# A change to a kernel

A Trainium2 kernel in raw Bass. Each change is traced through the code before it is run; then its result is given, and at the end why.

## The inputs

From the reference program:

~~~python
D_MODEL = 1024
BATCH = 1
SEQ = 1024
DEPTH = 2
CHUNK = 64
N_MIXERS = 2
EPS = 1e-6
A_HEADS = 16
A_HEAD_DIM = 64
A_Q_RANK = 256
A_KV_RANK = 128
IDX_HEADS = 8
IDX_DIM = 64
TOPK_MAX = 256
Q_BLOCK = 128
A_PROJ = A_Q_RANK + A_KV_RANK + IDX_DIM + IDX_HEADS
B_HEAD = 64
B_HEADS = D_MODEL // B_HEAD
DECAY_RANK = 64
AAA_RANK = 64
GATE_RANK = 128
GN_EPS = 64e-5
D_FF = 2816
CONV_W = 3
N_A = (DEPTH + 1) // 2
N_B = DEPTH // 2
kernel_name = 'hybrid_dsa_rwkv7_convffn_adaln'
_drawn_inputs = setup_inputs
def setup_inputs(seed: int = 0) -> dict:
    key = jax.random.key(seed)
    ks = iter(jax.random.split(key, 48))
    f32 = jnp.float32
    D = D_MODEL
    H, dh, C = A_HEADS, A_HEAD_DIM, A_KV_RANK
    def nrm(shape, scale):
        return jax.random.normal(next(ks), shape, f32) * scale
    def gain(shape):
        return 1.0 + nrm(shape, 0.05)
    return {
        'x': nrm((BATCH, SEQ, D), 1.0),
        'c': nrm((BATCH, D), 1.0),
        'ada_w': nrm((DEPTH, D, 6 * D), 0.5 * D ** -0.5),
        'ada_b': nrm((DEPTH, 6 * D), 0.02),
        'norm_mix': gain((DEPTH, D)),
        'norm_ffn': gain((DEPTH, D)),
        'norm_final': gain((D,)),
        'a_w_in': nrm((N_A, D, A_PROJ), D ** -0.5),
        'a_q_norm': gain((N_A, A_Q_RANK)),
        'a_kv_norm': gain((N_A, C)),
        'a_kidx_g': gain((N_A, IDX_DIM)),
        'a_kidx_b': nrm((N_A, IDX_DIM), 0.02),
        'a_w_uq': nrm((N_A, A_Q_RANK, H * dh), A_Q_RANK ** -0.5),
        'a_w_qi': nrm((N_A, A_Q_RANK, IDX_HEADS * IDX_DIM), A_Q_RANK ** -0.5),
        'a_w_uk': nrm((N_A, H, C, dh), C ** -0.5),
        'a_w_uv': nrm((N_A, H, C, dh), C ** -0.5),
        'a_w_o': nrm((N_A, H * dh, D), (H * dh) ** -0.5),
        'b_mu': jax.random.uniform(next(ks), (N_B, 6, D), f32),
        'b_w_r': nrm((N_B, D, D), D ** -0.5),
        'b_w_k': nrm((N_B, D, D), D ** -0.5),
        'b_w_v': nrm((N_B, D, D), D ** -0.5),
        'b_w_o': nrm((N_B, D, D), D ** -0.5),
        'b_w0': nrm((N_B, D), 0.5),
        'b_w1': nrm((N_B, D, DECAY_RANK), D ** -0.5),
        'b_w2': nrm((N_B, DECAY_RANK, D), 0.5 * DECAY_RANK ** -0.5),
        'b_a0': nrm((N_B, D), 0.1),
        'b_a1': nrm((N_B, D, AAA_RANK), D ** -0.5),
        'b_a2': nrm((N_B, AAA_RANK, D), 0.5 * AAA_RANK ** -0.5),
        'b_g1': nrm((N_B, D, GATE_RANK), D ** -0.5),
        'b_g2': nrm((N_B, GATE_RANK, D), GATE_RANK ** -0.5),
        'b_k_k': 0.85 + nrm((N_B, D), 0.05),
        'b_k_a': gain((N_B, D)),
        'b_r_k': nrm((N_B, B_HEADS, B_HEAD), 0.1),
        'b_gn_g': gain((N_B, D)),
        'b_gn_b': nrm((N_B, D), 0.02),
        'f_w_up': nrm((DEPTH, D, 2 * D_FF), D ** -0.5),
        'f_conv_w': nrm((DEPTH, CONV_W, 2 * D_FF), 0.6),
        'f_conv_b': nrm((DEPTH, 2 * D_FF), 0.02),
        'f_w_down': nrm((DEPTH, D_FF, D), D_FF ** -0.5),
    }
def setup_inputs(seed=0):
    import zlib
    import numpy as np
    out = dict(_drawn_inputs(seed))
    spreads = {}
    factors = {'a_q_norm': 2.908,
     'a_kv_norm': 6.264,
     'a_kidx_b': 5.265,
     'b_w1': 4.368,
     'b_w2': 4.084,
     'b_a0': 5.909,
     'b_k_k': 200.0,
     'b_k_a': 5.175,
     'b_gn_g': 27.645,
     'b_gn_b': 38.073,
     'f_conv_b': 6.689,
     'norm_ffn': 4.375}
    for name, (base, spread) in spreads.items():
        noise = np.random.default_rng([zlib.crc32(name.encode()), seed]).standard_normal(out[name].shape)
        drawn = base * np.exp(spread * noise) if base else spread * noise
        out[name] = __import__('jax').numpy.asarray(drawn.astype(out[name].dtype))
    for name, factor in factors.items():
        out[name] = (out[name] * factor).astype(out[name].dtype)
    return out
~~~

## The kernel

This version passes the check below. Parts that the changes do not touch are left out, as marked.

~~~python
from collections import namedtuple
from contextlib import ExitStack
import concourse.bass as bass
from concourse import mybir
F32 = mybir.dt.float32
F32R = mybir.dt.float32r
U8 = mybir.dt.uint8
I32 = mybir.dt.int32
I16 = mybir.dt.int16
BF16 = mybir.dt.bfloat16
ACT = mybir.ActivationFunctionType
ALU = mybir.AluOpType
AX_X = mybir.AxisListType.X
P = 128
S = 1024
D = 1024
KT = D // P
TT = S // P
HALF = 512
NH = S // HALF
PAIRS = KT
CHUNK = 64
# ... lines 23 to 46 left out
def param_columns():
    col, at, rows = {}, 0, []
# ... lines 49 to 59 left out
def alloc(k, stack):
    nc = k.nc
    k.sb = lambda name, shape, dt=F32: stack.enter_context(nc.sbuf_tensor(name, shape, dt))
    k.sem = lambda name: stack.enter_context(nc.semaphore(name))
# ... lines 64 to 70 left out
    k.ps = [stack.enter_context(nc.psum_tensor(f"ps{i}", [P, S], F32)) for i in range(4)]
    k.w_raw = [k.sb(f"w_raw{i}", [P, KT, P]) for i in range(2)]
    k.w_hi = [k.sb(f"w_hi{i}", [P, KT, P], F32R) for i in range(2)]
    k.w_lo = [k.sb(f"w_lo{i}", [P, KT, P], F32R) for i in range(2)]
    k.w_mu = k.sb("w_mu", [P, KT // 2, P])
# ... lines 76 to 79 left out
    k.w_used = k.sem("w_used")
    k.stage_done = k.sem("stage_done")
    k.stages = 0
    k.blocks = k.hi_extra = 0
    k.landed = [0, 0]
    k.parts = {"pe": [], "act": [], "dve": [], "pool": [], "sp": []}
    k.norms = k.norm_lo = k.norm_hi = k.norm_acc = k.norm_t = 0
    k.nm = {n: k.sem("nm_" + n) for n in
            ("scale", "sq", "acc", "sum", "ms", "root", "rinv", "bcast", "t", "hi", "lo")}
def mod_col(layer, which, t=0):
    return layer * 48 + which * KT + t
def stage_end(k):
    k.stages += 1
    n = 3 * k.stages
    for name in ("pe", "act", "dve"):
        def barrier(eng, n=n):
            eng.drain().then_inc(k.stage_done, 1)
            eng.wait_ge(k.stage_done, n)
        k.parts[name].append(barrier)
    return n
def passes3(pe, out, w_hi, w_lo, x_hi, x_lo, first, last):
    pe.matmul(out, w_hi, x_hi, start=first, stop=False)
    pe.matmul(out, w_hi, x_lo, start=False, stop=False)
    return pe.matmul(out, w_lo, x_hi, start=False, stop=last)
def split_block(k, pool, s, kts, b, hi0):
    for n, tiles in enumerate((slice(0, kts // 2), slice(kts // 2, kts))):
        raw, hi = k.w_raw[s][:, tiles, :], k.w_hi[s][:, tiles, :]
        one = k.ones[:, 0:1].unsqueeze(2).to_broadcast([P, kts // 2, P])
        pool.tensor_tensor(hi, raw, one, ALU.mult).then_inc(k.w_hi_done, 1)
# ... lines 109 to 115 stand in the diff
            if extra:
                extra(sp, i, n)
            sp.wait_ge(k.w_split, i * count + (b0 + n + 1))
            sp.dma_start(k.w_raw[n % 2][:, 0:kts, :], source(i)).then_inc(k.w_landed[n % 2], 16)
# ... lines 120 to 125 stand in the diff
    def sp_part(sp):
        if trips is None:
            load(sp, 0)
        else:
            with sp.Fori(0, trips) as i:
                load(sp, i)
    def pool_part(pool):
        if trips is None:
            split(pool, 0)
        else:
            with pool.Fori(0, trips) as i:
                split(pool, i)
    k.parts["sp"].append(sp_part)
    k.parts["pool"].append(pool_part)
    total = count * (trips or 1)
    k.blocks += total
    for s in range(2):
        k.landed[s] += 8 * total
    return b0
def stream_weights(k, count, source):
    return stream_loop(k, count // 2, [(lambda i, s=s: source(i, s), KT) for s in range(2)])
def stream_pieces(k, blocks):
    b0, landed, hi0 = k.blocks, list(k.landed), k.hi_extra
    waits = []
    for n, pieces in enumerate(blocks):
        landed[n % 2] += 16 * len(pieces)
        waits.append(landed[n % 2])
    def sp_part(sp):
        for n, pieces in enumerate(blocks):
            sp.wait_ge(k.w_split, b0 + n + 1)
            for c0, c1, src in pieces:
                sp.dma_start(k.w_raw[n % 2][:, :, c0:c1], src).then_inc(k.w_landed[n % 2], 16)
    def pool_part(pool):
        for n in range(len(blocks)):
            pool.wait_ge(k.w_landed[n % 2], waits[n])
            pool.wait_ge(k.w_used, b0 + n + 1)
# ... lines 162 to 167 left out
def block_done(k, eng, b):
    eng.wait_ge(k.w_used, b + 3)
def wait_split(k, pe, b, kt=None, kts=KT):
    if kt == 0:
        pe.wait_ge(k.w_half, b + 1)
    elif kt is None or kt == kts // 2:
        pe.wait_ge(k.w_split, b + 3)
def setup_stage(k, a):
# ... lines 176 to 178 left out
    def sem(name):
        owned.append(sems.enter_context(nc.semaphore(name)))
        return owned[-1]
    with ExitStack() as st:
        sb = lambda name, shape, dt=F32: st.enter_context(nc.sbuf_tensor(name, shape, dt))
# ... lines 184 to 187 left out
        nsq = [sb(f"nsq{i}", [P, S]) for i in range(2)]
# ... lines 189 to 237 left out
    def pe_part(pe):
        pe.sem_inc(k.w_used, 2)
# ... lines 240 to 242 left out
        for i, (at, rows) in enumerate(PTILES):
# ... lines 244 to 257 left out
        for kt in range(KT):
# ... lines 259 to 265 left out
    def act_part(act):
        n = 0
        for i, tile in enumerate(PARAM_ROWS):
            at = 0
            for name, rows in tile:
# ... lines 271 to 274 left out
                elif name.startswith("kidx"):
                    src = a.a_kidx_g if name == "kidx_g" else a.a_kidx_b
# ... lines 277 to 291 left out
        for kt in range(KT):
# ... lines 293 to 297 left out
        for i, (at, rows) in enumerate(PTILES):
# ... lines 299 to 372 left out
def norm_stage(k, gain, layer=None, which=None, hi=None, lo=None, plain=None, keep=None, t=None):
# ... lines 374 to 382 left out
    halves = 1 if modulated else 2
# ... lines 384 to 410 left out
    def dve_part(dve):
# ... lines 412 to 428 left out
        for half in range(halves):
            cols = slice(half * (S // halves), (half + 1) * (S // halves))
# ... lines 431 to 447 left out
def ffn_stage(k, a, layer):
# ... lines 449 to 454 left out
        sb = lambda name, shape, dt=F32: st.enter_context(nc.sbuf_tensor(f"{name}_{layer}", shape, dt))
# ... lines 456 to 465 left out
        before = 3 * k.stages
# ... lines 467 to 482 left out
    UPS = 2 * FF_TILES
# ... lines 484 to 517 left out
    b0 = stream_loop(k, None, [(lambda i, n=n: up_block(0, 0, n), KT) for n in range(UPS)], first_loads)
# ... lines 519 to 529 left out
    def pe_up(pe, T, O, b, first=False, mod=None):
        if first:
# ... lines 532 to 534 left out
            for kt in range(KT):
                pe.wait_ge(k.nm["lo"], norm0 + kt + 1)
                for n in range(2):
                    wait_split(k, pe, b + n, kt)
                    for half in range(NH):
                        cols = slice(half * HALF, (half + 1) * HALF)
# ... lines 541 to 544 left out
        for n in range(2 if first else 0, UPS):
# ... lines 546 to 553 left out
            for kt in range(KT):
                wait_split(k, pe, b + n, kt)
                for half in range(NH):
                    cols = slice(half * HALF, (half + 1) * HALF)
                    last = passes3(pe, k.ps[n][:, cols], k.w_hi[n % 2][:, kt, :], k.w_lo[n % 2][:, kt, :],
                                   hn_hi[:, kt, cols], hn_lo[:, kt, cols], kt == 0, kt == KT - 1)
            last.then_inc(k.w_used, 1)
    def pe_down(pe, T, O, b, q, T_up=None):
        for m in range(KT):
# ... lines 563 to 568 left out
            for kt in range(FF_TILES):
                wait_split(k, pe, b + m, kt, FF_TILES)
                for half in range(NH):
                    cols = slice(half * HALF, (half + 1) * HALF)
# ... lines 573 to 575 left out
            last.then_inc(k.w_used, 1)
# ... lines 577 to 586 left out
        pe_up(pe, tiles0, outs0, b0, first=True)
# ... lines 588 to 594 left out
    def act_up(act, i, q, T, b, slot):
        col = lambda base, s: k.pc[:, bass.ds(i * (2 * FF_TILES) + (q * FF_TILES + s + base), 1)]
        for s in range(FF_TILES):
            for wi in range(2):
                block_done(k, act, b + (2 * s + wi))
                act.wait_ge(f["g_free"], T + (s + 1))
                act.activation(u[wi][:, 2:S + 2], k.ps[2 * s + wi][:, :], ACT.Copy).then_inc(f["u_copy"], 1)
# ... lines 602 to 606 left out
            act.activation(g_hi[:, slot * FF_TILES + s, :], c[1][:, :], ACT.Copy).then_inc(f["g_hi"], 1)
    def dve_up(dve, i, q, T, slot, between=None):
        for s in range(FF_TILES):
# ... lines 610 to 622 left out
            dve.tensor_tensor(g_lo[:, slot * FF_TILES + s, :], c[1][:, :],
                              g_hi[:, slot * FF_TILES + s, :].bitcast(F32), ALU.subtract).then_inc(f["g_free"], 1)
            if s == 0 and between:
                between()
    def dve_down(dve, b, last=False):
# ... lines 628 to 650 left out
    def dve_part(dve):
        dve.wait_ge(k.nm["lo"], norm0 + KT)
# ... lines 653 to 657 left out
        with dve.Fori(0, PARTS // 2) as i:
            for q in range(2):
                def between():
                    if q == 0:
                        dve_mod(dve, i, 1)
                    else:
                        dve_mod_end(dve, i)
                        dve_mod(dve, i + 1, 0)
                dve_up(dve, i, q + 1, i * (2 * FF_TILES) + (tiles0 + (q + 1) * FF_TILES), 1 - q,
                       between if layer == 0 else None)
# ... lines 668 to 670 left out
        dve_down(dve, b2, last=True)
# ... lines 672 to 675 left out
    stage_end(k)
def split_tiles(k, name, src, hi, lo, landed=None):
    hi_done, lo_done = k.sem(name + "_hi_done"), k.sem(name + "_lo_done")
    def act_part(act):
        for kt in range(KT):
            if landed:
                act.wait_ge(landed[kt], 16)
            act.activation(hi[:, kt, :], src[:, kt, :], ACT.Copy).then_inc(hi_done, 1)
    def dve_part(dve):
        for kt in range(KT):
            dve.wait_ge(hi_done, kt + 1)
            dve.tensor_tensor(lo[:, kt, :], src[:, kt, :], hi[:, kt, :].bitcast(F32), ALU.subtract
                              ).then_inc(lo_done, 1)
# ... lines 689 to 706 stand in the diff
                                   x_hi[:, kt, cols], x_lo[:, kt, cols], kt == 0, kt == KT - 1)
            last.then_inc(k.w_used, 1)
        front.pe_end(pe)
    def dve_part(dve):
        for m in range(KT):
            block_done(k, dve, b0 + m)
            gate = gate_col + m
            dve.scalar_tensor_tensor(out=k.h[:, m, :], in0=k.ps[m % 3][:, :], scalar=k.mod[:, gate:gate + 1],
                                     in1=k.h[:, m, :], op0=ALU.mult, op1=ALU.add).then_inc(resid, 1)
            front.dve(dve, m)
    def act_part(act):
        for m in range(KT):
            act.wait_ge(resid, m + 1)
            front.act(act, m)
# ... lines 721 to 726 stand in the diff
    sb = lambda st, name, shape, dt=F32: st.enter_context(nc.sbuf_tensor("d_" + name, shape, dt))
    before = 3 * k.stages
    spill = nc.dram_tensor("dsa_h", (KT, P, S), F32, kind="Internal").ap()
    kidx = sb(perm, "kidx", [P, S])
    lat = sb(perm, "lat", [P, 3 * S])
# ... lines 732 to 765 left out
    b0 = stream_pieces(k, [[(0, P, w_in[:, :, 0:P])], [(0, P, w_in[:, :, P:2 * P])],
# ... lines 767 to 783 left out
    sem = {n: sems.enter_context(nc.semaphore("d_" + n)) for n in (
        "w_landed", "spilled", "kidx_low",
        "m_acc", "m_ps", "m_done",
        "evac", "cmat", "wi_ps", "wi_done", "cent_ps", "cent", "sq", "sum", "ms", "root", "rinv", "bcast", "kidx", "lat",
        "scale", "iota", "edge", "near",
        "qi_ps", "qi_sb", "pre_ps", "pre_sb",
# ... lines 790 to 798 left out
    def hs(h):
        return slice(64 * h, 64 * h + 64)
    def bank(i):
        return k.ps[i // 2][:, (i % 2) * HALF:(i % 2 + 1) * HALF]
    def dist_of(s, c0=0, c1=None):
        at = s * (s + 1) // 2 * P
# ... lines 805 to 808 left out
    BITS = 32
    SIGNED = (5, 6)
    COMMON = 20
# ... lines 812 to 826 left out
    def sp_part(sp):
        sp.wait_ge(k.stage_done, before)
        for dst, src in ((w_uq, a.a_w_uq[0].rearrange("(t p) n -> p t n", p=P)),
# ... lines 830 to 832 left out
            sp.dma_start(dst, src).then_inc(sem["w_landed"], 16)
        for kt in range(KT):
# ... lines 835 to 837 left out
        for kt in range(KT):
# ... lines 839 to 842 left out
        for kt in range(KT):
# ... lines 844 to 851 left out
    def pe_prep(pe):
        def block(m, kt):
            wait_split(k, pe, b0 + m, kt)
            for n in range(NH):
                cols = slice(n * HALF, (n + 1) * HALF)
# ... lines 857 to 860 left out
        for kt in range(KT):
# ... lines 862 to 869 left out
        for n in range(NH):
            cols = slice(n * HALF, (n + 1) * HALF)
# ... lines 872 to 953 left out
    def blocks(A):
# ... lines 955 to 1036 left out
        last.then_inc(sem["y_ps"], 1)
    def pe_attention(pe):
# ... lines 1039 to 1056 left out
        for o in range(3 * PAIRS):
# ... lines 1058 to 1062 left out
            for c in range(NH):
                cols = slice(c * HALF, (c + 1) * HALF)
# ... lines 1065 to 1117 left out
    def act_attention(act):
# ... lines 1119 to 1133 left out
        for o in range(3 * PAIRS):
            m, src = o % PAIRS, k.ps[2 + o % 2]
# ... lines 1136 to 1166 left out
                        act.wait_ge(sem["y_ps"], A - 1)
# ... lines 1168 to 1171 left out
                act.wait_ge(sem["y_ps"], A)
# ... lines 1173 to 1203 left out
    def settle(dve, i, r):
        own, signed, first, last = SEARCHES[i]
        cols = slice(own[0] - 2, own[-1] - 1)
# ... lines 1207 to 1209 left out
        if signed is not None:
# ... lines 1211 to 1214 left out
            cols = slice(min(cols.start, one.start), max(cols.stop, one.stop))
# ... lines 1216 to 1275 left out
    SECOND, ALONE, LAST = 2 * PAIRS + 1, 2 * PAIRS + 1 + COMMON, 6 * PAIRS
# ... lines 1277 to 1282 left out
    def rounds_alone(A):
        if ALONE <= A < LAST - 4:
            at = lambda n: COMMON + (BITS - COMMON) * (n - ALONE) // (LAST - 4 - ALONE)
            return 2, range(at(A), at(A + 1))
        if LAST - 1 <= A < LAST + 6:
            at = lambda n: COMMON + (BITS - COMMON) * (n - LAST + 1) // 7
# ... lines 1289 to 1369 left out
                pool.wait_ge(sem["y_ps"], 8)
# ... lines 1371 to 1385 left out
def late_mods(k, a, room, nsq, w0, ready, x, x_hi, x_lo):
# ... lines 1387 to 1393 left out
    b0 = stream_loop(k, None, [(lambda i, m=m: w_o[:, :, m * P:(m + 1) * P], KT) for m in range(KT)])
# ... lines 1395 to 1397 left out
        w, kt = w0 + n // KT, n % KT
# ... lines 1399 to 1415 left out
    def pe_part(pe):
        for m in range(KT):
            if m >= 3:
                pe.wait_ge(resid, m - 2)
            for kt in range(KT):
# ... lines 1421 to 1423 left out
                for n in range(NH):
                    cols = slice(n * HALF, (n + 1) * HALF)
# ... lines 1426 to 1432 left out
        w, kt = n // KT, n % KT
# ... lines 1434 to 1458 left out
    x_ready = split_tiles(k, "d_o", x, x_hi, x_lo)
# ... lines 1460 to 1464 left out
def rwkv_project(k, a, scr, pool_const, pieces):
    nc = k.nc
    st = ExitStack()
    sb = lambda name, shape, dt=F32: st.enter_context(nc.sbuf_tensor("rp_" + name, shape, dt))
    sem = {n: k.sem("rp_" + n) for n in ("const", "t", "x", "hi", "lo", "hid", "w2", "half", "free", "sec", "ev")}
    RING = 4
    stored = [k.sem(f"rp_stored{i}") for i in range(2)]
    before = 3 * k.stages
    hn = sb("hn", [P, KT, S + 1])
    x_hi, x_lo = sb("x_hi", [P, KT, S + 1], F32R), sb("x_lo", [P, KT, S + 1], F32R)
# ... lines 1475 to 1486 left out
    b0, landed0, hi_done0 = k.blocks, list(k.landed), 2 * k.blocks + k.hi_extra
# ... lines 1488 to 1495 left out
    def halves(n):
        return slice(n * (KT // 2), (n + 1) * (KT // 2))
# ... lines 1498 to 1520 left out
    def scaled_pool(pool, j, n):
        kts, at = halves(n), hi_done0 + 5 * (2 * j + n)
        cur, prev = k.w_raw[j][:, kts, :], k.w_mu[:, :, :]
        hi = [k.w_hi[s][:, kts, :] for s in range(2)]
        lo = [k.w_lo[s][:, kts, :] for s in range(2)]
# ... lines 1526 to 1548 left out
    def split_pool(pool, j, n):
        kts = halves(n)
        one = k.ones[:, 0:1].unsqueeze(2).to_broadcast([P, KT // 2, P])
        for s in range(2):
            raw, hi = k.w_raw[s][:, kts, :], k.w_hi[s][:, kts, :]
# ... lines 1554 to 1574 left out
            act.wait_ge(sem["lo"], n - 2)
# ... lines 1576 to 1578 left out
        i, kt = n // KT, n % KT
# ... lines 1580 to 1583 left out
        act.activation(x_hi[:, n % KT, 1:S + 1], x[n % 3][:, :], ACT.Copy).then_inc(sem["hi"], 1)
    def mix_act(act, i):
        for kt in range(KT):
# ... lines 1587 to 1590 left out
        for kt in range(2):
# ... lines 1592 to 1600 left out
        for kt in range(KT):
            n = KT * i + kt
            dve.wait_ge(sem["hi"], n + 1)
            dve.tensor_tensor(x_lo[:, kt, 1:S + 1], x[n % 3][:, :], x_hi[:, kt, 1:S + 1].bitcast(F32), ALU.subtract
                              ).then_inc(sem["lo"], 1)
# ... lines 1606 to 1608 left out
        for kt in range(KT):
# ... lines 1610 to 1629 left out
    def second_pe(pe, o):
# ... lines 1631 to 1635 left out
        if o < KT:
            for n in range(NH):
                cols = slice(n * HALF, (n + 1) * HALF)
# ... lines 1639 to 1642 left out
        else:
            for h in range(2):
                m = 2 * (o - KT) + h
                for n in range(NH):
                    cols = slice(n * HALF, (n + 1) * HALF)
# ... lines 1648 to 1651 left out
    def pair_pe(pe, j):
        i, last_of = (j - R0) // (KT // 2), (j - R0) % (KT // 2) == KT // 2 - 1
        for kt in range(KT):
# ... lines 1655 to 1660 left out
                pe.wait_ge(sem["lo"], KT * i + kt + 1)
# ... lines 1662 to 1664 left out
            for s in range(2):
# ... lines 1666 to 1669 left out
                for n in range(NH):
                    cols = slice(n * HALF, (n + 1) * HALF)
# ... lines 1672 to 1686 left out
    def store(act, n, row, m, done, count):
        act.wait_ge(done, count)
        act.dma_start(scr[row, m, :, :], stage[n % RING][:, :]).then_inc(stored[n // 2 % 2], 16)
# ... lines 1690 to 1693 left out
    def second_act(act, o, n):
# ... lines 1695 to 1702 left out
        for h in range(2):
            row, m = ((W_, A_)[h], o) if o < KT else (G_, 2 * (o - KT) + h)
            store(act, n + h, row, m, sem["ev"], n + h + 1)
    def pair_act(act, j, n):
        act.wait_ge(k.w_used, b0 + 2 * j + 4)
        row, i = (R_, K_, V_)[(j - R0) // (KT // 2)], (j - R0) % (KT // 2)
        for s in range(2):
            act.activation(slot_act(act, n + s), k.ps[bank_pair(j)[s]][:, :], ACT.Copy).then_inc(sem["ev"], 1)
        for s in range(2):
            store(act, n + s, row, 2 * i + s, sem["ev"], n + s + 1)
    def act_part(act):
        act.wait_ge(sem["const"], 4)
        act.wait_ge(k.nm["hi"], hn_done)
        act.wait_ge(k.nm["lo"], lo0 + KT)
        ahead_act(act, 0)
        act.wait_ge(k.w_used, b0 + 4)
        act.activation(wa_h[0:64, :], k.ps[0][0:64, :], ACT.Tanh).then_inc(sem["hid"], 1)
        act.activation(wa_h[64:P, :], k.ps[0][64:P, :], ACT.Copy).then_inc(sem["hid"], 1)
        for kt in range(KT):
            if kt == KT - 1:
                act.wait_ge(k.w_used, b0 + 6)
# ... lines 1724 to 1756 left out
def rwkv_stage(k, a):
    nc = k.nc
    scr = nc.dram_tensor("rwkv_scratch", (6, PAIRS, P, S), F32, kind="Internal").ap()
    yscr = nc.dram_tensor("rwkv_y", (PAIRS, P, S), F32, kind="Internal").ap()
    st = consts = ExitStack()
    sb = lambda name, shape, dt=F32: st.enter_context(nc.sbuf_tensor("rc_" + name, shape, dt))
    C64 = CHUNK
# ... lines 1764 to 1773 left out
    def hs(h):
        return slice(64 * h, 64 * h + 64)
    consts_done = [0]
    CONST_PIECES = 9
    def pool_const(pool, piece):
# ... lines 1779 to 1787 left out
        def level(lv, part):
# ... lines 1789 to 1793 left out
            lo = part * half
# ... lines 1795 to 1802 left out
        elif piece == 3:
# ... lines 1804 to 1808 left out
            for h in range(2):
                done(pool.memset(heads2[hs(h), h:h + 1], 1.0))
                done(pool.memset(same[hs(h), hs(h)], 1.0))
            done(pool.memset(carry[:, :], 1.0))
            done(pool.memset(carry[:, :].rearrange("p (c t) -> p c t", t=CHUNK)[:, :, 0:1], 0.0))
        elif piece == 4:
            for part in range(2):
                level(0, 1 - part)
                for c in range(2):
                    done(pool.tensor_copy(first[hs(c), part, :], mask[hs(c), hs(c)]))
            level(1, 1)
            for c in range(2):
                done(pool.tensor_copy(first[hs(c), 2, :], mask[hs(c), hs(c)]))
        elif piece < CONST_PIECES:
            level(piece - 3, 1)
            for c in range(2):
                done(pool.tensor_copy(block[hs(c), piece - 5, :], mask[hs(c), hs(c)]))
# ... lines 1826 to 1828 left out
    before = 3 * k.stages
    st = ExitStack()
    BLK = S // P
    LV = range(1, 6)
    STEPS = 2 * BLK
    UPD = STEPS - 2
    T_A, T_B, T_K, G_M, G_BR, G_KA, G_KR = range(7)
# ... lines 1836 to 1866 stand in the diff
    y_lo = st.enter_context(nc.sbuf_tensor("rc_y_lo", [P, KT, S], F32R))
    nsq = st.enter_context(nc.sbuf_tensor("rc_nsq", [P, 3, S], F32))
    st.close()
    def bank(i):
        return k.ps[i // 2][:, (i % 2) * HALF:(i % 2 + 1) * HALF]
    def two(i):
        return k.ps[i][:, :].rearrange("p (b c) -> p b c", b=2)
    def at(x):
        return slice(x * C64, (x + 1) * C64)
    sem = {n: k.sem("rc_" + n) for n in (
        "k_ld", "w_ld", "a_ld", "r_ld", "v_ld", "g_ld", "gn_ld", "store", "omka",
        "sq", "km1", "na", "km", "scan", "cump", "exp", "pend", "sum", "max", "rs", "kk",
        "ar1", "kt", "rk", "b", "ar0", "bt", "bon_ps", "bon", "bv",
        "t_ps", "t_sb", "g2_ps", "g2_sb", "g3_ps", "g3_sb", "id_sb", "tb_ps", "tb_sb", "ks_ps", "ks_sb",
        "s0_ps", "sx", "s_ps", "s_sb", "q_ps", "q_sb", "y_ps", "y_sb",
        "s1", "yc", "ysq", "vrs", "gn", "z", "tp", "y")}
    for n in ("z_ps", "z_sb", "u_ps", "u_sb", "l_ps", "l_sb"):
        sem[n] = [k.sem(f"rc_{n}{x}") for x in range(2)]
# ... lines 1885 to 1887 left out
    def halves(i):
        return slice(i * HALF, (i + 1) * HALF)
# ... lines 1890 to 1892 left out
    def sp_part(sp):
        sp.wait_ge(k.stage_done, before)
        def load_k(q):
            sp.wait_ge(sem["kk"], 2 * q)
            sp.wait_ge(sem["km"], q)
            sp.dma_start(k_in, scr[K_, q, :, :]).then_inc(sem["k_ld"], 16)
        def load_w(q):
            sp.wait_ge(sem["ar0"], q)
# ... lines 1901 to 1910 left out
        def load_gn(p):
            sp.wait_ge(sem["gn"], p)
            sp.dma_start(gng, a.b_gn_g[0:1, p * P:(p + 1) * P].to_broadcast([P, P])).then_inc(sem["gn_ld"], 16)
        def store(p):
            sp.wait_ge(sem["y"], p + 1)
            sp.dma_start(yscr[p, :, :], g_in[:, :]).then_inc(sem["store"], 16)
            sp.wait_ge(sem["store"], 16 * (p + 1))
# ... lines 1918 to 1926 left out
        for p in range(PAIRS):
# ... lines 1928 to 1931 left out
                load_k(p + 2)
                load_w(p + 2)
                load_a(p + 2)
            if p:
# ... lines 1936 to 1942 stand in the diff
        act.wait_ge(sem["ar0"], q)
        act.activation(kk[:, :], k_in, ACT.Square, scale=col("b_k_k", q)).then_inc(sem["sq"], 1)
    def km1_act(act, q):
        act.wait_ge(sem["a_ld"], 16 * q + 16)
        act.wait_ge(sem["omka"], 1)
        act.wait_ge(sem["rk"], q)
        act.wait_ge(sem["kt"], q)
        if q >= 3:
            act.wait_ge(sem["s1"], 6 * (q - 2))
        act.activation(km[:, :], a_in, ACT.Identity, bias=omka[:, q:q + 1], scale=col("b_k_a", q)
                       ).then_inc(sem["km1"], 1)
    def decay_act(act, q):
        act.wait_ge(sem["scan"], 2 * q + 2)
        act.wait_ge(sem["ar1"], q)
# ... lines 1957 to 1972 left out
    def ln_act(act, q, i):
        act.wait_ge(sem["max"], 2 * q + i + 1)
        act.activation(kk[:, halves(i)], kk[:, halves(i)], ACT.Ln).then_inc(sem["rs"], 1)
    def rs_act(act, q, i):
        act.wait_ge(sem["rs"], 4 * q + i + 1)
        act.activation(kk[:, halves(i)], kk[:, halves(i)], ACT.Exp, scale=-0.5).then_inc(sem["rs"], 1)
# ... lines 1979 to 1981 left out
        dve.wait_ge(sem["kt"], q)
        dve.tensor_tensor_scan(cum[:, halves(i)], carry[:, halves(i)], w_in[:, halves(i)], 0.0, ALU.mult, ALU.add
                               ).then_inc(sem["scan"], 1)
    def rkw_dve(dve, q):
        dve.wait_ge(sem["bon_ps"], q)
        dve.tensor_scalar(rkw[:, :], heads2[:, :], col("b_r_k", q), None, ALU.mult).then_inc(sem["bon"], 1)
    def max_dve(dve, q, i):
        dve.wait_ge(sem["sum"], 2 * q + i + 1)
        dve.tensor_scalar(kk[:, halves(i)], bank(6 + i), 1e-24, None, ALU.max).then_inc(sem["max"], 1)
    def kk_dve(dve, q, i):
        dve.wait_ge(sem["rs"], 4 * q + i + 3)
        dve.scalar_tensor_tensor(out=kk[:, halves(i)], in0=k_in[:, halves(i)], scalar=col("b_k_k", q),
                                 in1=kk[:, halves(i)], op0=ALU.mult, op1=ALU.mult).then_inc(sem["kk"], 1)
    def bon_dve(dve, q):
        dve.wait_ge(sem["bon_ps"], q + 1)
        if q >= 2:
            dve.wait_ge(sem["bv"], q - 1)
        dve.tensor_copy(bonus[:, q % 2, :], bank(6)[:, 0:STEPS]).then_inc(sem["bon"], 1)
    def sums_pe(pe, q):
# ... lines 2001 to 2004 left out
        for i in range(2):
            pe.matmul(bank(6 + i), same[:, :], kk[:, halves(i)], start=True, stop=True).then_inc(sem["sum"], 1)
# ... lines 2007 to 2013 left out
    def blocks(t):
        return t.rearrange("p (b t) -> p b t", t=P)
    def before_sum(eng, q):
        eng.wait_ge(sem["scan"], 2 * q + 2)
        eng.tensor_tensor(w_in, cum[:, :], w_in, ALU.subtract).then_inc(sem["cump"], 1)
    def scaled_key(eng, q):
        eng.wait_ge(sem["km1"], q + 1)
        eng.wait_ge(sem["k_ld"], 16 * q + 16)
        eng.tensor_tensor(km[:, :], km[:, :], k_in, ALU.mult).then_inc(sem["km"], 1)
# ... lines 2023 to 2025 left out
    def receive_pool(pool, q):
        pool.wait_ge(sem["exp"], 3 * q + 1)
        pool.wait_ge(sem["r_ld"], 16 * q + 16)
        if q >= 2:
            pool.wait_ge(sem["q_sb"], 4 * (q - 1))
        pool.tensor_tensor(ar[q % 2][:, :, 1, :], blocks(r_in), blocks(dec[:, :]), ALU.mult).then_inc(sem["ar1"], 1)
    def early_pool(pool, q):
        pool.wait_ge(sem["exp"], 3 * q + 3)
        pool.wait_ge(sem["km"], q + 1)
# ... lines 2035 to 2037 left out
        pool.tensor_tensor(k_t[:, :], km[:, :], cum[:, :], ALU.mult).then_inc(sem["kt"], 1)
    def bonus_key(pool, q):
        pool.wait_ge(sem["ar1"], q + 1)
        pool.wait_ge(sem["km"], q + 1)
        pool.tensor_tensor(r_in, r_in, km[:, :], ALU.mult).then_inc(sem["rk"], 1)
    def receiving_key(eng, q):
        eng.wait_ge(sem["kk"], 2 * q + 2)
        eng.wait_ge(sem["exp"], 3 * q + 3)
        eng.tensor_tensor(ar[q % 2][:, :, 0, :], blocks(kk[:, :]), blocks(w_in), ALU.mult).then_inc(sem["ar0"], 1)
# ... lines 2047 to 2056 left out
    def s1_dve(dve, p, i):
        g = slice(i * BLK, (i + 1) * BLK)
        dve.wait_ge(sem["y_sb"], p + 1)
        dve.tensor_reduce(sm[:, 0, g], heads(flat(y_n)[:, halves(i)]), AX_X, ALU.add).then_inc(sem["s1"], 1)
        if i:
            dve.wait_ge(sem["s1"], 6 * p + 2)
            dve.tensor_scalar(sm[:, 1, :], sm[:, 0, :], 1.0 / 64, None, ALU.mult).then_inc(sem["s1"], 1)
    def s2_dve(dve, p, i):
        g = slice(i * BLK, (i + 1) * BLK)
        dve.wait_ge(sem["ysq"], p + 1)
        dve.tensor_reduce(sm[:, 2, g], heads(km[:, halves(i)]), AX_X, ALU.add).then_inc(sem["s1"], 1)
        if i:
            dve.wait_ge(sem["s1"], 6 * p + 5)
            dve.tensor_scalar(sm[:, 3, :], sm[:, 2, :], 1.0 / 64, GN_EPS, ALU.mult, ALU.add).then_inc(sem["s1"], 1)
    def log_act(act, p):
        act.wait_ge(sem["s1"], 6 * p + 6)
        act.activation(sm[:, 4, :], sm[:, 3, :], ACT.Ln).then_inc(sem["vrs"], 1)
    def root_act(act, p):
        act.wait_ge(sem["vrs"], 2 * p + 1)
        act.activation(sm[:, 5, :], sm[:, 4, :], ACT.Exp, scale=-0.5).then_inc(sem["vrs"], 1)
# ... lines 2077 to 2080 left out
    def squares(eng, p):
        eng.wait_ge(sem["yc"], 2 * p + 1)
        eng.wait_ge(sem["rk"], min(p + 3, PAIRS))
        eng.tensor_tensor(km[:, :], flat(y_n), flat(y_n), ALU.mult).then_inc(sem["ysq"], 1)
    def gain(eng, p):
# ... lines 2086 to 2093 left out
        eng.wait_ge(sem["bv"], p + 1)
        eng.tensor_tensor(flat(y_n), flat(y_n), bv[:, :], ALU.add).then_inc(sem["z"], 1)
    def bonus_pool(pool, p):
# ... lines 2097 to 2100 left out
        pool.tensor_tensor(heads(bv[:, :]), heads(flat(v_n)), bonus[:, p % 2, :].unsqueeze(2).to_broadcast(wide), ALU.mult
                           ).then_inc(sem["bv"], 1)
# ... lines 2103 to 2118 left out
    step_out = bank(7)[:, 0:C64]
    def transposes_pe(pe, p, x):
# ... lines 2121 to 2123 left out
        else:
            if p:
                pe.wait_ge(sem["q_sb"], 4 * p)
# ... lines 2127 to 2129 left out
            pe.wait_ge(sem["kt"], p + 1)
            pe.wait_ge(sem["ar0"], p + 1)
            pe.wait_ge(sem["bt"], p + 1)
        for i, src in enumerate((ar[u][:, x, 0, :], b_t[:, block_x], k_t[:, block_x], v_t[:, block_x])):
            last = pe.transpose(bank(6)[:, i * P:(i + 1) * P], src, k.ident[:, :])
        last.then_inc(sem["t_ps"], 1)
    def removed_pe(pe, p, x):
# ... lines 2137 to 2139 left out
        else:
            pe.wait_ge(sem["ar1"], p + 1)
            pe.wait_ge(sem["ar0"], p + 1)
            pe.wait_ge(sem["bt"], p + 1)
            if p:
                pe.wait_ge(sem["q_sb"], 4 * p)
# ... lines 2146 to 2158 left out
    def key_pe(pe, p, x):
# ... lines 2160 to 2163 left out
            pe.wait_ge(sem["kt"], p + 1)
            if p:
                pe.wait_ge(sem["sx"], 2 * p)
        for c in range(2):
            for h in range(2):
                pe.matmul(g[hs(c), h, 0:C64], ar[u][hs(h), x, 0, hs(c)], k_t[hs(h), toks(x, c)], start=True, stop=True)
        for c in range(2):
            for h in range(2):
                last = pe.matmul(g[hs(c), h, C64:P], k_t[hs(h), toks(x, c)], ar[u][hs(h), x, 1, hs(c)],
                                 start=True, stop=True)
        last.then_inc(sem["g3_ps"], 1)
    def chain_pe(pe, p, e):
# ... lines 2176 to 2178 left out
        if e == 1:
            pe.wait_ge(sem["sx"], 2 * p + 2)
            pe.wait_ge(sem["q_ps"], 2 * p + 2)
            pe.wait_ge(sem["q_sb"], 4 * p + 4)
        else:
            pe.wait_ge(sem["s_sb"], UPD * p + e - 1)
# ... lines 2185 to 2194 stand in the diff
    def levels_pe(pe, p, lv):
        for h in range(2):
            if lv > LV[0]:
                pe.wait_ge(sem["u_sb"][h], 5 * p + lv - 1)
            else:
# ... lines 2200 to 2202 left out
            for x in range(BLK):
                for c in range(2):
                    last = pe.matmul(bank(4 + h)[hs(1 - c), at(x)], tg[hs(c), x, h, G_M, :], ul[hs(c), 0, h, x, :],
                                     start=True, stop=True)
            last.then_inc(sem["z_ps"][h], 1)
        for h in range(2):
# ... lines 2209 to 2213 left out
            for x in range(BLK):
                for c in range(2):
                    begin = lv == LV[0] and x == 0
                    u_last = pe.matmul(bank(h)[hs(c), at(x)], ul[hs(1 - c), 1, h, x, :], z[hs(1 - c), h, x, :],
# ... lines 2218 to 2225 left out
    def both_out(c):
        return k.ps[(3, 1)[c]][:, :].rearrange("p (x w t) -> p x w t", w=2, t=C64)
# ... lines 2228 to 2231 left out
    def tail_pe(pe, p):
# ... lines 2233 to 2258 left out
        last.then_inc(sem["q_ps"], 1)
# ... lines 2260 to 2271 left out
        last.then_inc(sem["q_ps"], 1)
    def eye_act(act):
        for out in (ul[:, 0, :, :, :], ul[:, 1, :, :, :], z[:, :, :, :]):
            act.activation(out.rearrange("p h x c -> p (h x) c"),
                           id64[:, :].unsqueeze(1).to_broadcast([P, 2 * BLK, C64]), ACT.Copy).then_inc(sem["id_sb"], 1)
    def y_act(act, p):
        act.wait_ge(sem["y_ps"], p + 1)
        if p:
            act.wait_ge(sem["tp"], p)
        act.activation(y_n[:, :, :].rearrange("p x (h c) -> p h x c", h=2),
                       two(2).rearrange("p h (x c) -> p h x c", x=BLK), ACT.Copy).then_inc(sem["y_sb"], 1)
    def copies_act(act, p, x):
# ... lines 2284 to 2288 left out
        if x == 0 and p:
            act.wait_ge(sem["bv"], p)
        act.activation(v_n[:, x, :], bank(6)[:, 3 * P:4 * P], ACT.Copy).then_inc(sem["t_sb"], 1)
    def levels_act(act, p, lv, h):
        act.wait_ge(sem["u_ps"][h], 5 * p + lv)
        act.activation(ul[:, 0, h, :, :].rearrange("p x c -> p (x c)"), bank(h), ACT.Copy).then_inc(sem["u_sb"][h], 1)
# ... lines 2295 to 2298 left out
    def tail_act(act, p):
        for i in range(4):
            h, x0 = part_of(i)
            act.wait_ge(sem["tb_ps"], 4 * p + i + 1)
            act.activation(tb[:, x0:x0 + 4, h, :, :], four(TB[i]), ACT.Copy).then_inc(sem["tb_sb"], 1)
# ... lines 2304 to 2324 left out
    def removed_dve(dve, p, x):
# ... lines 2326 to 2332 left out
        src = g[:, :, :].rearrange("p h (i c) -> p i h c", c=C64)[:, 2:4, :, :]
        dve.copy_predicated(ul[:, :, :, x, :], first[:, 0:2, :].unsqueeze(2).to_broadcast([P, 2, 2, C64]), src
# ... lines 2335 to 2340 left out
    def levels_dve(dve, p, lv, h):
        dve.wait_ge(sem["z_ps"][h], 5 * p + lv)
        src = bank(4 + h).rearrange("p (x c) -> p x c", c=C64)
        if lv == LV[0]:
            dve.copy_predicated(z[:, h, :, :], first[:, 2, :].unsqueeze(1).to_broadcast([P, BLK, C64]), src
                                ).then_inc(sem["z_sb"][h], 1)
        else:
            dve.tensor_tensor(z[:, h, :, :], src, block[:, lv - 2, :].unsqueeze(1).to_broadcast([P, BLK, C64]), ALU.mult
                              ).then_inc(sem["z_sb"][h], 1)
# ... lines 2350 to 2358 stand in the diff
        sums_pe(pe, 0)
        bon_pe(pe, 0)
        for p in range(PAIRS):
            transposes_pe(pe, p, 0)
            removed_pe(pe, p, 0)
# ... lines 2364 to 2374 left out
                sums_pe(pe, p + 1)
            for lv in LV:
                levels_pe(pe, p, lv)
                if lv == 2 and p + 1 < PAIRS:
                    bon_pe(pe, p + 1)
# ... lines 2380 to 2386 stand in the diff
        km1_act(act, 0)
        for i in range(2):
            ln_act(act, 0, i)
        for i in range(2):
            rs_act(act, 0, i)
# ... lines 2392 to 2396 left out
        for p in range(PAIRS):
# ... lines 2398 to 2415 left out
            for lv in LV:
                for s in range(2):
                    levels_act(act, p, lv, s)
                    if more and (lv, s) in ((1, 1), (2, 0)):
                        ln_act(act, q, 1 - s)
                    if p and (lv, s) == (3, 1):
                        log_act(act, p - 1)
                        root_act(act, p - 1)
# ... lines 2424 to 2432 stand in the diff
            scan_dve(dve, 0, i)
        before_sum(dve, 0)
        rkw_dve(dve, 0)
        for i in range(2):
# ... lines 2437 to 2483 left out
            s1_dve(dve, PAIRS - 1, s)
        centre(dve, PAIRS - 1)
        squares(dve, PAIRS - 1)
        for s in range(2):
# ... lines 2488 to 2493 stand in the diff
        bonus_key(pool, 0)
        early_pool(pool, 0)
        for p in range(PAIRS):
            q = p + 1
# ... lines 2498 to 2514 left out
            bonus_pool(pool, p)
    k.parts["sp"].append(sp_part)
    k.parts["pool"].append(pool_all)
    k.parts["dve"].append(dve_const)
# ... lines 2519 to 2533 stand in the diff
    nc = k.nc
    RING = 4
    with ExitStack() as st:
        y = st.enter_context(nc.sbuf_tensor("y", [P, KT, S], F32))
        row = [st.enter_context(nc.sbuf_tensor(f"out_row{i}", [P, D], F32)) for i in range(RING)]
# ... lines 2539 to 2552 left out
    def act_part(act):
        for tt in range(0, TT, 2):
# ... lines 2555 to 2557 left out
            act.activation(row[tt % RING][:, :], k.ps[banks[tt % 3]][:, :], ACT.Copy).then_inc(copied[0], 1)
# ... lines 2559 to 2628 left out
~~~

## The check

Each version is built for the chip and then run in the instruction-level simulator with its race detector on. The run must end, and the outputs must be finite and agree with the reference within bounds. A version can fail by a data race, a semaphore race, a deadlock, NaN or inf, wrong values, a read of memory that it has not written, or a refusal by the build. The simulator fills memory that was never written with NaN and refuses most reads of bytes that still belong to an earlier tile.

## Change 1, to the kernel above

~~~diff
--- before.py
+++ after.py
@@ -109,7 +109,7 @@
         pool.wait_ge(k.w_hi_done, b * 2 + (hi0 + n + 1))
         pool.tensor_tensor(k.w_lo[s][:, tiles, :], raw, hi.bitcast(F32), ALU.subtract
                            ).then_inc(k.w_split if n else k.w_half, 1)
-def stream_loop(k, trips, blocks, extra=None):
+def stream_loop(k, trips, blocks, extra=None, between=None):
     b0, landed0, hi0, count = k.blocks, list(k.landed), k.hi_extra, len(blocks)
     def load(sp, i):
         for n, (source, kts) in enumerate(blocks):
@@ -120,6 +120,8 @@
     def split(pool, i):
         for n, (_, kts) in enumerate(blocks):
             s, b = n % 2, i * count + (b0 + n)
+            if between:
+                between(pool, n)
             pool.wait_ge(k.w_landed[s], i * (8 * count) + (landed0[s] + 16 * (n // 2) + 16))
             pool.wait_ge(k.w_used, b + 1)
             split_block(k, pool, s, kts, b, hi0)
@@ -689,18 +691,16 @@
     k.parts["act"].append(act_part)
     k.parts["dve"].append(dve_part)
     return lo_done
-def project_residual(k, name, w, nsq, x_hi, x_lo, x_ready, gate_col):
-    b0 = stream_loop(k, None, [(lambda i, m=m: w[:, :, m * P:(m + 1) * P], KT) for m in range(KT)])
+def project_residual(k, name, w, nsq, x_hi, x_lo, begun, gate_col, extra, between):
+    b0 = stream_loop(k, None, [(lambda i, m=m: w[:, :, m * P:(m + 1) * P], KT) for m in range(KT)], extra, between)
     resid = k.sem(name + "_resid")
     front = NormFront(k, [nsq[:, i, :] for i in range(2)], k.ps[3][:, HALF:HALF + TT], nsq[:, 2, :])
     def pe_part(pe):
-        for m in range(KT):
+        for m in range(begun, KT):
             if m >= 3:
                 pe.wait_ge(resid, m - 2)
             for kt in range(KT):
                 wait_split(k, pe, b0 + m, kt)
-                if m == 0:
-                    pe.wait_ge(x_ready, kt + 1)
                 for n in range(NH):
                     cols = slice(n * HALF, (n + 1) * HALF)
                     last = passes3(pe, k.ps[m % 3][:, cols], k.w_hi[m % 2][:, kt, :], k.w_lo[m % 2][:, kt, :],
@@ -721,6 +721,7 @@
     k.parts["pe"].append(pe_part)
     k.parts["act"].append(act_part)
     k.parts["dve"].append(dve_part)
+    return b0
 def dsa_stage(k, a):
     nc = k.nc
     perm, early, scratch = ExitStack(), ExitStack(), ExitStack()
@@ -1836,31 +1837,40 @@
     raw = sb("raw", [P, 4, S])
     r_in, k_in, w_in, a_in = (raw[:, i, :] for i in range(4))
     v_t = sb("v_t", [P, S])
-    ar = [sb(f"ar{i}", [P, BLK, 2, P]) for i in range(2)]
+    ar1 = sb("ar1", [P, BLK, 2, P])
     b_t = sb("b_t", [P, S])
     k_t = sb("k_t", [P, S])
-    p_end = [sb(f"p_end{i}", [P, STEPS]) for i in range(2)]
-    bonus = sb("bonus", [P, 2, STEPS])
-    gng = k.w_mu[:, 1, :]
     dec = sb("dec", [P, S])
     kk = sb("kk", [P, S])
-    km = sb("km", [P, S])
     cum = sb("cum", [P, S])
-    sm = sb("sm", [P, 6, STEPS])
-    rkw = sb("rkw", [P, 2])
     v_n = sb("v_n", [P, BLK, P])
-    y_n = sb("y_n", [P, BLK, P])
-    g_in = sb("g_in", [P, S])
-    bv = sb("bv", [P, S])
     tg = sb("tg", [P, BLK, 2, 7, C64])
     ul = sb("ul", [P, 2, 2, BLK, C64])
     z = sb("z", [P, 2, BLK, C64])
     tb = sb("tb", [P, BLK, 2, 2, C64])
     ks = sb("ks", [P, BLK, 2, 2, C64])
+    ar = [sb("ar0", [P, BLK, 2, P]), ar1]
+    km = sb("km", [P, S])
+    y_n = sb("y_n", [P, BLK, P])
+    g_in = sb("g_in", [P, S])
+    bv = sb("bv", [P, S])
     sx = sb("sx", [P, BLK, 2, C64])
-    q_t, mt = (k.w_raw[i][:, :, :].rearrange("p a (b t) -> p (a b t)", t=C64).rearrange("p (c x t) -> p c x t", c=2, t=C64)
-               for i in range(2))
+    p_end = [sb(f"p_end{i}", [P, STEPS]) for i in range(2)]
+    bonus = sb("bonus", [P, 2, STEPS])
+    sm = sb("sm", [P, 6, STEPS])
+    rkw = sb("rkw", [P, 2])
+    gng = k.w_mu[:, 1, :]
     state = [k.w_mu[:, 0, i * C64:(i + 1) * C64] for i in range(2)]
+    def steps_of(p, i):
+        if p + 1 < PAIRS:
+            room = k.w_raw[i][:, :, :].rearrange("p a (b t) -> p (a b t)", t=C64)
+        else:
+            room = ar[0][:, 4 * i:4 * i + 4, :, :].rearrange("p x w t -> p (x w t)")
+        return room.rearrange("p (c x t) -> p c x t", c=2, t=C64)
+    def q_of(p):
+        return steps_of(p, 0)
+    def m_of(p):
+        return steps_of(p, 1)
     st.close()
     y_t = st.enter_context(nc.sbuf_tensor("rc_y_t", [P, KT, S], F32))
     y_hi = st.enter_context(nc.sbuf_tensor("rc_y_hi", [P, KT, S], F32R))
@@ -1936,7 +1946,6 @@
                 load_gn(p)
                 store(p - 1)
             sp.dma_start(g_in[:, :], scr[G_, p, :, :]).then_inc(sem["g_ld"], 16)
-        store(PAIRS - 1)
     def square_act(act, q):
         act.wait_ge(sem["k_ld"], 16 * q + 16)
         act.wait_ge(sem["b"], q)
@@ -2185,10 +2194,10 @@
         now = state[e % 2] if e > 1 else sx[:, 0, 0, :]
         if e <= UPD:
             for h in range(2):
-                last = pe.matmul(step_out[hs(h), :], mt[hs(h), c, x, :], now[hs(h), :], start=True, stop=True)
+                last = pe.matmul(step_out[hs(h), :], m_of(p)[hs(h), c, x, :], now[hs(h), :], start=True, stop=True)
             last.then_inc(sem["s_ps"], 1)
         for h in range(2):
-            last = pe.matmul(bank(4 + h)[hs(c), at(x)], q_t[hs(h), c, x, :], now[hs(h), :],
+            last = pe.matmul(bank(4 + h)[hs(c), at(x)], q_of(p)[hs(h), c, x, :], now[hs(h), :],
                              start=False, stop=True, skip_group_check=True)
         if e > UPD:
             last.then_inc(sem["y_ps"], 1)
@@ -2350,9 +2359,9 @@
     def tail_dve(dve, p):
         dve.wait_ge(sem["q_ps"], 2 * p + 1)
         for c in range(2):
-            dve.tensor_tensor(q_t[:, c, :, :], both_out(c)[:, :, 1, :], ar[p % 2][:, :, 1, hs(c)], ALU.add
+            dve.tensor_tensor(q_of(p)[:, c, :, :], both_out(c)[:, :, 1, :], ar[p % 2][:, :, 1, hs(c)], ALU.add
                               ).then_inc(sem["q_sb"], 1)
-            dve.tensor_tensor(mt[:, c, :, :], both_out(c)[:, :, 0, :],
+            dve.tensor_tensor(m_of(p)[:, c, :, :], both_out(c)[:, :, 0, :],
                               id64[:, :].unsqueeze(1).to_broadcast([P, BLK, C64]), ALU.add).then_inc(sem["q_sb"], 1)
     def pe_all(pe):
         pe.wait_ge(masks, 1)
@@ -2380,7 +2389,28 @@
             tail_pe(pe, p)
         for e in range(STEPS):
             chain_pe(pe, PAIRS - 1, e)
+        for kt in range(KT - 1):
+            out_pe(pe, 0, kt)
+        for kt in range(3):
+            out_pe(pe, 1, kt)
         back_pe(pe, PAIRS - 1)
+        for kt in range(3, KT - 2):
+            out_pe(pe, 1, kt)
+        out_pe(pe, 0, KT - 1)
+        for kt in range(KT - 2, KT):
+            out_pe(pe, 1, kt)
+    def out_pe(pe, m, kt):
+        wait_split(k, pe, b0 + m, kt)
+        if kt < KT - 1:
+            pe.wait_ge(lo_done, kt + 1)
+        else:
+            pe.wait_ge(lo_last, 1)
+        for n in range(NH):
+            cols = halves(n)
+            last = passes3(pe, k.ps[m][:, cols], k.w_hi[m][:, kt, :], k.w_lo[m][:, kt, :], y_hi[:, kt, cols], y_lo[:, kt, cols],
+                           kt == 0, kt == KT - 1)
+        if kt == KT - 1:
+            last.then_inc(k.w_used, 1)
     def act_all(act):
         act.wait_ge(masks, 1)
         square_act(act, 0)
@@ -2424,9 +2454,18 @@
                     if more and (lv, s) in ((3, 1), (4, 0)):
                         rs_act(act, q, 1 - s)
             tail_act(act, p)
+        act.wait_ge(sem["bv"], PAIRS)
+        act.wait_ge(sem["q_ps"], 2 * PAIRS)
+        for kt in range(KT - 1):
+            act.wait_ge(y_back[kt], 16)
+            high_act(act, kt, y_t[:, kt, :])
         y_act(act, PAIRS - 1)
         log_act(act, PAIRS - 1)
         root_act(act, PAIRS - 1)
+        act.wait_ge(sem["y"], PAIRS)
+        high_act(act, KT - 1, g_in[:, :])
+    def high_act(act, kt, src):
+        act.activation(y_hi[:, kt, :], src, ACT.Copy).then_inc(hi_done, 1)
     def dve_all(dve):
         dve.wait_ge(masks, 1)
         for i in range(2):
@@ -2488,6 +2527,9 @@
             s2_dve(dve, PAIRS - 1, s)
         gain(dve, PAIRS - 1)
         gate_dve(dve, PAIRS - 1)
+        dve.wait_ge(hi_done, KT)
+        dve.wait_ge(sem["y"], PAIRS)
+        dve.tensor_tensor(y_lo[:, KT - 1, :], g_in[:, :], y_hi[:, KT - 1, :].bitcast(F32), ALU.subtract).then_inc(lo_last, 1)
     def pool_all(pool):
         negate_pool(pool, 0)
         receive_pool(pool, 0)
@@ -2519,15 +2561,24 @@
     k.parts["pe"].append(pe_all)
     k.parts["act"].append(act_all)
     k.parts["dve"].append(dve_all)
-    stage_end(k)
-    y_back = [k.sem(f"rc_y_back{kt}") for kt in range(KT)]
-    def act_back(act):
-        act.wait_ge(sem["store"], 16 * PAIRS)
-        for kt in range(KT):
-            act.dma_start(y_t[:, kt, :], yscr[kt, :, :]).then_inc(y_back[kt], 16)
-    k.parts["act"].append(act_back)
-    lo_done = split_tiles(k, "rc_y", y_t, y_hi, y_lo, y_back)
-    project_residual(k, "rc", a.b_w_o[0].rearrange("(k p) n -> p k n", p=P), nsq, y_hi, y_lo, lo_done, mod_col(1, 2))
+    y_back = [k.sem(f"rc_y_back{kt}") for kt in range(KT - 1)]
+    hi_done, lo_done, lo_last = (k.sem("rc_y_" + n) for n in ("hi", "lo", "lo_last"))
+    def loads_sp(sp, i, n):
+        if n == 0:
+            sp.wait_ge(sem["y_ps"], PAIRS - 1)
+        if n == 2:
+            sp.wait_ge(sem["q_sb"], 4 * PAIRS)
+            sp.wait_ge(sem["q_ps"], 2 * PAIRS)
+            for kt in range(KT - 1):
+                sp.dma_start(y_t[:, kt, :], yscr[kt, :, :]).then_inc(y_back[kt], 16)
+    def lows_pool(pool, n):
+        if n == 1:
+            for kt in range(KT - 1):
+                pool.wait_ge(hi_done, kt + 1)
+                pool.tensor_tensor(y_lo[:, kt, :], y_t[:, kt, :], y_hi[:, kt, :].bitcast(F32), ALU.subtract
+                                   ).then_inc(lo_done, 1)
+    b0 = project_residual(k, "rc", a.b_w_o[0].rearrange("(k p) n -> p k n", p=P), nsq, y_hi, y_lo, 2, mod_col(1, 2),
+                          loads_sp, lows_pool)
     stage_end(k)
     consts.close()
 def out_stage(k, a):
~~~

### Trace

1. Hunks in order.
 - `stream_loop` gains `between`, called on pool before block n's waits.
 - `project_residual` takes `begun`, `extra` and `between`, loses the `x_ready` wait, and returns b0.
 - The rwkv buffers are reordered. `ar1` goes low. `ar0`, km, y_n, g_in, bv, sx and the small tiles go last.
 - `q_t`/`mt` become `q_of(p)`/`m_of(p)`: w_raw for p 0..6, halves of `ar[0]` for p = 7.
 - `store(PAIRS - 1)` goes, so pair 7 stays in g_in.
 - `chain_pe` and `tail_dve` use the new views.
 - `out_pe` is added: PSUM ps[0]/ps[1], w_half/w_split, lo_done, lo_last, w_used.
 - ACT gets `high_act`, DVE gets the last low part, pool gets `lows_pool`, SP gets `loads_sp`.
 - One `stage_end`, `act_back` and `split_tiles` for rc_y are removed.

2. Does the early y_t/y_hi/y_lo/nsq overlay anything still live? Offsets per partition from raw, in KiB:
 - raw 0-16, v_t 16-20, ar1 20-28 (8·2·128·4 B), b_t 28-32, k_t 32-36, dec 36-40, kk 40-44, cum 44-48, v_n 48-52.
 - tg 52-80 (8·2·7·64·4 = 28 KiB), ul 80-88, z 88-92, tb 92-100, ks 100-108.
 - ar0 108-116, then km, y_n, g_in, bv and sx.
 After `st.close()`, y_t is 0-32, y_hi 32-64, y_lo 64-96 and nsq (3·4 KiB) 96-108. The overlay ends exactly where ar0 starts. Everything that the last chain and the tail of pair 7 need (ar0, y_n, g_in, bv, km, sx, sm, p_end) lies above 108. The total is not raised.

3. Who orders the y_t DMAs after the reads of raw, v_t and ar1? SP at n = 2 waits `sem["q_sb"], 4 * PAIRS` (32) and `sem["q_ps"], 2 * PAIRS` (16). q_ps 16 is the last matmul of `tail_pe(7)`. By then PE has met kt, ar0, ar1 and bt for pair 7, so the producers reading raw have completed. bonus_key rewrites r_in for `bon_pe(7)`, issued in p = 6; its opening waits are left out. `tail_dve(7)` reads ar[1], covered by q_sb 32. The DRAM source yscr[0..6] is written by `store(p)`, which itself waits `16 * (p + 1)` on SP. The last call is store(6), at p = 7, before these loads in SP's stream.

4. y_hi writes by ACT: kt 0..6 cover 32-60 (k_t, dec, kk, cum, v_n, part of tg). The tg, k_t and other PE readers are done at q_ps 16. v_n has a second reader, `bonus_pool(7)` on pool, which q_ps does not cover. ACT has `act.wait_ge(sem["bv"], PAIRS)` first, which closes it. y_lo by pool waits hi_done, so it inherits q_ps 16 for tg, ul and z. y_lo kt 7 (92-96, tb) is written by DVE after hi_done 8. nsq (tb, ks) is touched by the residual front after block 0's w_used.

5. Does `q_of(7)` in ar[0] overwrite a live operand? [P,4,2,128] flattens to 1024 = 2·8·64, so the shape holds. Pair 6's readers of ar[0] on PE are transposes, removed and key, all earlier there than q_ps 15, which `tail_dve(7)` awaits. DVE's own read in tail_dve(6) was signalled by q_sb 28. Pair 7 takes its receiver data from ar[1], and no pair 8 refills ar[0]. `chain_pe(6)` uses p + 1 = 7 < 8, so w_raw, as tail_dve(6) did.

6. Weights into w_raw while chain 6 reads it? SP at n = 0 waits y_ps ≥ 7, the end of chain 6. Block 1's load follows on SP. `state` and `gng` sit in w_mu, which the stream does not write. Block 2 into w_raw[0] waits w_split b0 + 3, meaning block 0 is split (the counter starts two ahead, as `b + 3` in wait_split shows).

7. Cyclic wait?
 - SP: y_ps 7, loads 0 and 1, then q_sb 32 and q_ps 16, seven y DMAs, then block 2.
 - Pool: pool_all ends with bonus_pool(7), block 0 splits, then hi_done 1..7, lows, block 1.
 - ACT: bv 8, q_ps 16, y_back 0..6, seven highs, y_act(7).
 - PE: chain 7 on DVE's state, then out_pe(0,0..6) on lo_done 1..7 and block 0, out_pe(1,0..2) on block 1, back_pe(7), out_pe(1,3..5), out_pe(0,7) on lo_last.
 lo_last needs y 8 and hi_done 8. hi_done 8 needs y 8, which needs back_pe(7), issued before the first lo_last wait. y_act needs y_ps 8, from before any out_pe. No edge goes backwards.

8. Counters. w_used: out_pe(0,7) increments for block 0, then out_pe(1,7) for block 1, then m = 2 onwards. Pool's block 2 waits b0 + 3, block 0's end, and DVE's block_done(b0) is the same value. out_pe(1,0) waits w_half b0 + 2, out_pe(1,4) w_split b0 + 4. hi_done is incremented by ACT alone, lo_done by pool alone, and each y_back by one DMA of 16.

9. PSUM. Chain 7 uses banks 4, 5 and 7; out_pe uses banks 0-3. both_out(1) is ps[1], and chain e = 1 waits q_sb `4 * p + 4` = 32, so DVE has left it. ps[0] held levels and ks data whose copies feed tail_pe, and last the s0_ps product, read by given_dve(7); chain e = 1 waits sx `2 * p + 2` = 16 for that read. m = 2 writes ps[2], read by y_act(7). PE already passed lo_last, which follows y 8 and so y_sb. The PSUM page's zero region is one bank, so alternating m = 0 and m = 1 does not clear partial sums. back_pe's bank is left out. A use of ps[0] or ps[1] would break the open sums; the printed lines do not settle it, though splitting m = 1 around back_pe shows no conflict by itself.

10. Operands and names. Pool subtracts SBUF fp32 into F32R, the same form as split_block's w_lo. No pool operand is PSUM. Semaphores rc_y_hi and rc_y_lo share names with tensors, but so do rc_kk and rc_km, each a tensor and a semaphore. out_pe, b0 and hi_done are read by closures that run after rwkv_stage binds them. g_in is read by ACT and DVE after y 8, and no DMA refills it. y_t[7] is neither written nor read.

11. The removed barrier ordered PE, ACT and DVE before the residual. lo_done/lo_last replace it for PE, w_used for DVE and resid for ACT. No fault was found. The riskiest access is y_hi over v_n and tg, closed by `act.wait_ge(sem["bv"], PAIRS)` together with q_ps 16. The remaining doubt is back_pe's hidden bank. The forecast is a pass.

Verdict before the run: it passes the check (chance of passing: 82 in 100).

### Result

The version passed the check. It also gave the right result on a Trainium2 chip.

## Why change 1 passed

A near version failed with a data race:

~~~text
RaceCondition: Single-core race (core 0)
WRITE(rc_y_hi) without proper synchronization with prior op READ(rc_v_n) which is Pool instruction #898, but this WRITE is only synchronized with Pool instructions through #897.
Prior Instruction I-2306 :  PL TensorTensor wait:S[rc_z]>=7 out=[dt.float32@rc_bv_set:[[1024, 128], [1, 1024]]] in=[dt.float32@rc_v_n_set:[[1024, 128], [1, 1024]], dt.float32@rc_bonus_set+16:[[32, 128], [1, 16], [0, 64]]] op=AluOpType.mult  update:S[rc_bv]++1
[cut]
~~~

From that version to this one:

~~~diff
--- before.py
+++ after.py
@@ -2455,4 +2455,6 @@
                         rs_act(act, q, 1 - s)
             tail_act(act, p)
+        act.wait_ge(sem["bv"], PAIRS)
+        act.wait_ge(sem["q_ps"], 2 * PAIRS)
         for kt in range(KT - 1):
             act.wait_ge(y_back[kt], 16)
~~~

The riskiest access is ACT's `high_act` for kt = 4. `y_hi` starts 32 KiB above `raw`, so this tile fills 48 to 52 KiB, exactly where `v_n` lies. Pair 7's `v_n` has a reader outside PE: `bonus_pool` on Pool, which writes `bv` and increments `bv`. `act.wait_ge(sem["bv"], PAIRS)` waits for the eighth increment, so that read has finished before any high tile is written.

The near version lacked this line and the `q_ps` wait beside it. Its message names the pair: WRITE(rc_y_hi) against Pool instruction #898, a multiply that reads `rc_v_n_set` and updates `rc_bv`, while the write was ordered only through #897. The remaining path, `y_back`, comes from SP, which waits for `q_sb` and `q_ps`; neither follows `bonus_pool(7)`. SP's own `q_ps` wait already covers the PE readers, so the `bv` line is the one that removes the named race, and the added `q_ps` line is likely redundant (alone: not run).

The deciding rule comes from the message and the code: a write into reused bytes must be ordered after every earlier reader on every engine. Elsewhere `q_of(7)` sits in `ar[0]`, above 108 KiB, after pair 6's last use.

The trace in hindsight. Step 4 decided it: it found `bonus_pool(7)` as the reader that q_ps does not cover and quoted the `bv` wait, the very pair in the message. Step 2 is false where it says "Everything that the last chain and the tail of pair 7 need" lies above 108: the tail reads `ar1` at 20-28 and writes `tb` at 92-100, and `state` is in `w_mu`. Steps 3 and 4 order the `ar1` and `tb` reuse, so the finding stands. Step 9 left `back_pe`'s bank open, and step 3 the opening waits of `bon_pe`; the pass settles both for the simulator, and the chip run gave the right result.

To carry over. When a stage barrier is replaced by point waits and new tiles overlay old ones, list for each overlaid tile every engine that still reads it, and find the wait that covers each; a count from PE says nothing of a Pool reader whose completion does not follow from the waits that PE had passed.
